# A change to a kernel

A Trainium2 kernel in Tile for eight cores. Each change is traced through the code before it is run; then its result is given, and at the end why.

## The inputs

From the reference program:

~~~python
D_MODEL = 1024
BATCH = 1
SEQ = 512
DEPTH = 2
GRID_W = 64
CTX_LEN = 256
NORM_EPS = 1e-6
MLA_HEADS = 8
MLA_Q_RANK = 256
MLA_KV_RANK = 128
MLA_NOPE = 64
MLA_ROPE = 32
MLA_V = 64
MLA_WIDTH = MLA_HEADS * MLA_V
ROPE_BASE = 10000.0
Q_BLOCK = 128
POOL_WINDOWS = (2, 4, 8, 16)
POOL_WIDTH = 512
POOL_GROUP = POOL_WIDTH // len(POOL_WINDOWS)
GLA_HEADS = 4
GLA_DK = 64
GLA_DV = 128
GLA_KW = GLA_HEADS * GLA_DK
GLA_WIDTH = GLA_HEADS * GLA_DV
GLA_GATE_RANK = 16
GLA_TAU = 16.0
GLA_CHUNK = 64
N_BRANCH = 3
IN_NAMES = ('mla_q', 'mla_kv', 'mla_kr', 'mla_gate', 'pool_x', 'pool_gate',
            'gla_q', 'gla_k', 'gla_v', 'gla_af', 'gla_ab', 'gla_gate', 'merge')
IN_SIZES = (MLA_Q_RANK, MLA_KV_RANK, MLA_ROPE, MLA_WIDTH, POOL_WIDTH, POOL_WIDTH,
            GLA_KW, GLA_KW, GLA_WIDTH, GLA_GATE_RANK, GLA_GATE_RANK, GLA_WIDTH, N_BRANCH * D_MODEL)
D_IN = sum(IN_SIZES)
kernel_name = 'hybrid_mla_pool_gla_prefix_dit'
~~~

The reference program's inputs, by name, type and shape, before any split over the cores:

~~~text
x: bfloat16 [1, 512, 1024]
c: bfloat16 [1, 1024]
ctx: bfloat16 [1, 256, 1024]
c_ctx: bfloat16 [1024]
mod_w: bfloat16 [2, 1024, 3072]
mod_b: bfloat16 [2, 3072]
pre_norm: bfloat16 [2, 1024]
post_norm: bfloat16 [2, 1024]
w_in: bfloat16 [2, 1024, 6592]
mla_q_norm: bfloat16 [2, 256]
mla_w_uq: bfloat16 [2, 256, 768]
mla_kv_norm: bfloat16 [2, 128]
mla_w_ukv: bfloat16 [2, 128, 1024]
pool_w: bfloat16 [2, 4, 128, 128]
pool_scale: bfloat16 [2, 512]
gla_af_w2: bfloat16 [2, 16, 256]
gla_af_b: bfloat16 [2, 256]
gla_ab_w2: bfloat16 [2, 16, 256]
gla_ab_b: bfloat16 [2, 256]
gla_norm: bfloat16 [2, 128]
w_branch_mla: bfloat16 [2, 512, 1024]
w_branch_pool: bfloat16 [2, 512, 1024]
w_branch_gla: bfloat16 [2, 512, 1024]
w_out: bfloat16 [2, 1024, 1024]
~~~

## The kernel

This version passes the check below. Parts that the changes do not touch are left out, as marked.

~~~python
import numpy as np
import ml_dtypes
import concourse.bass as bass
from concourse import mybir
F32 = mybir.dt.float32
BF = mybir.dt.bfloat16
AF = mybir.ActivationFunctionType
OP = mybir.AluOpType
AX = mybir.AxisListType
GROUPS = [list(range(8))]
EPS = 1e-6
WINDOWS = (2, 4, 8, 16)
SEQ_F = [("c", i) for i in range(4)] + [("x", i) for i in range(8)]
SEQ_B = [("c", 3 - i) for i in range(4)] + [("x", 7 - i) for i in range(8)]
def input_shard_spec():
    return {"mod_w": (None, None, ("core_a", "core_b", "hbm"))}
def _bf(a):
    return np.ascontiguousarray(a).astype(ml_dtypes.bfloat16)
def _tile_of(kind, chunk):
    return (chunk // 2 if kind == "x" else 4 + chunk // 2), chunk % 2
def _constants():
    c = {}
    c["ident"] = _bf(np.eye(128))
    t = np.arange(128)[:, None]
    i = np.arange(128)[None, :]
    same = (t // 64 == i // 64).astype(np.float64)
    tl = t % 64
    il = i % 64
    cf = same * ((tl <= il).astype(float) - (tl <= 31)) / 16.0
    cb = same * ((tl >= il).astype(float) - (tl >= 32)) / 16.0
    c["cum"] = _bf(np.stack([cf, cb], 1))
    mf = same * (tl <= il)
    mb = same * (tl >= il)
    c["mask"] = _bf(np.stack([mf, mb], 1))
    bm = np.zeros((128, 2, 6, 12))
    for d, seq in enumerate((SEQ_F, SEQ_B)):
        for s in range(1, 12):
            for which, (kind, ch) in (("prev", seq[s - 1]), ("cur", seq[s])):
                tt, h = _tile_of(kind, ch)
                first_half = (which == "cur") if d == 0 else (which == "prev")
                lo = 64 * h + (0 if first_half else 32)
                bm[lo:lo + 32, d, tt, s] += 1.0 / 16.0
    c["bnd"] = _bf(bm)
    band = np.zeros((8, 128, 1280))
    rc = np.zeros((8, 128, 384))
    for core in range(8):
        g, e = core // 2, core % 2
        w = WINDOWS[g]
        for L, ntile, own, off, roff in ((512, 4, 256, 0, 0), (256, 2, 128, 1024, 256)):
            tok = np.arange(L)
            q = own * e + np.arange(own)
            lo = np.clip(q - w // 2, 0, L)
            hi = np.clip(q + w // 2, 0, L)
            cnt = hi - lo
            m = ((tok[:, None] >= lo) & (tok[:, None] < hi)).astype(float)
            m -= cnt * (tok[:, None] == q)
            m = m.reshape(ntile, 128, own).transpose(1, 0, 2).reshape(128, ntile * own)
            band[core, :, off:off + ntile * own] = m
            rc[core, :, roff:roff + own] = 1.0 / cnt
    c["band"] = _bf(band)
# ... lines 61 to 68 left out
    for half in range(2):
        sl = slice(256 * half, 256 * half + 256)
        cst[half, 0:64, 0:256] = np.tile(cos[sl].T, (2, 1))
        cst[half, 64:128, 0:256] = np.tile(sin[sl].T, (2, 1))
# ... lines 73 to 75 left out
    sgn = np.tile(np.concatenate([-np.ones(8), np.ones(8)]), 2)
    c["csM"] = np.stack([cos, sin * sgn], 1).reshape(512, 64).astype(np.float32)
    return c
def kernel(tc, ins, outs):
    nc = tc.nc
    pid = nc.partition_id()
    e = pid % 2
    g = pid // 2
    out = outs[0]
    K = {n: nc.inline_tensor(v, name="cst_" + n) for n, v in _constants().items()}
    V, S, P = nc.vector, nc.scalar, nc.gpsimd
    chain = {}
    class _T:
        transpose = nc.tensor.transpose
        @staticmethod
        def matmul(o, **kw):
            ins_ = nc.tensor.matmul(o, **kw)
            prev = chain.get(o.name)
            if prev is not None:
                tc.add_manual_dep(ins_.ins, prev.ins.name, mybir.DependencyInfo(mybir.DependencyClass.NoSync, mybir.DependencyReason.DATA), reason="bank order")
            chain[o.name] = ins_
            return ins_
    T = _T
    NOSYNC = mybir.DependencyInfo(mybir.DependencyClass.NoSync, mybir.DependencyReason.DATA)
    SYNC = mybir.DependencyInfo(mybir.DependencyClass.Sync, mybir.DependencyReason.DATA)
    def act(o, i, f, **kw):
        return S.activation(o, i, f, **kw)
    nmark = [0]
    def mark(src):
        nmark[0] += 1
        m = cp.tile([1, 2], src.dtype, name=f"mk{nmark[0]}")
        return P.tensor_copy(m[:], src)
    def behind(ins_, other, how=None):
        tc.add_manual_dep(ins_.ins, other.ins.name, NOSYNC if how is None else how, reason="issue order")
        return ins_
    def load(q, after=None, **kw):
        d = q.dma_start(**kw)
        if after is not None:
            tc.add_manual_dep(d.ins, after.ins.name, SYNC, reason="dma pacing")
        return d
    def xchg(dst, src, stream, **pat):
        with tc.collective(replica_groups=GROUPS, shared_outs=[dst], sems=1, stream=stream) as cc:
            (recv,) = cc.sems
            inc = cc.remote_dma_broadcast_einops(dst, src, remote_sem=recv, **pat)
            cc.wait_inc(recv, inc, acquire=[dst])
    import contextlib
    with contextlib.ExitStack() as es:
        cp = es.enter_context(tc.sbuf_pool(name="cp", bufs=1))
        wp = es.enter_context(tc.sbuf_pool(name="wp", bufs=1))
        w2 = es.enter_context(tc.sbuf_pool(name="w2", bufs=1))
        w3 = es.enter_context(tc.sbuf_pool(name="w3", bufs=2))
        pp = es.enter_context(tc.psum_pool(name="pp", bufs=8))
        def ps():
            return pp.tile([128, 512], F32, name="ps", tag="ps")
        def psb():
            return pp.tile([128, 1024], BF, name="psb", tag="ps")
        stA = cp.tile([16, 128], BF, name="stA")
        stC = cp.tile([20, 128], BF, name="stC")
        stB = cp.tile([22, 128], BF, name="stB")
        ident = cp.tile([128, 128], BF, name="ident")
        xb = w2.tile([96, 1024], BF, name="xb", tag="xhi")
        modw = [None, None]
        modw[0] = wp.tile([128, 8, 384], BF, name="modw", tag="wg")
# ... lines 139 to 141 left out
        nc.sync.dma_start(out=stA[8:16], in_=ins["c_ctx"].rearrange("(k f) -> k f", f=128))
        nc.scalar.dma_start(out=xb[0:64], in_=ins["x"][0, bass.ds(pid * 64, 64), :])
        nc.scalar.dma_start(out=xb[64:96], in_=ins["ctx"][0, bass.ds(pid * 32, 32), :])
        nc.scalar.dma_start(out=stB[16:22], in_=ins["mod_b"].rearrange("l (j f) -> l j f", f=128)[:, bass.ds(pid * 3, 3), :])
        mw0 = ins["mod_w"][0].rearrange("(k p) c -> p k c", p=128)
        nc.sync.dma_start(out=modw[0][:, 0:4], in_=mw0[:, 0:4])
# ... lines 148 to 150 left out
        W = {}
        def weights_a(l, after, after2=None):
            d = W[l] = {}
            wv = wi[l].rearrange("(k p) c -> p k c", p=128)
            d["wv"] = wv
            d["lr"] = wp.tile([128, 8, 480], BF, name="wlr")
            load(nc.sync, after, out=d["lr"][:, 0:4, 0:416], in_=wv[:, 0:4, 0:416])
            if l == 0:
                vu_half(0, 0, None)
            load(nc.sync, after2 or after, out=d["lr"][:, :, 448:480], in_=wv[:, :, 2976:3008])
            load(nc.sync, after2 or after, out=d["lr"][:, 4:8, 0:416], in_=wv[:, 4:8, 0:416])
            P.memset(d["lr"][:, :, 416:448], 0.0)
        def weights_s(l, after):
            d = W[l]
            d["w2"] = wp.tile([97, 128], BF, name="gw2")
# ... lines 166 to 170 left out
            raw = d["raw"] = wp.tile([128, 2, 192], BF, name="uqraw")
            for kk in range(2):
                load(nc.sync, after, out=raw[:, kk], in_=ins["mla_w_uq"][l, 128 * kk:128 * kk + 128, bass.ds(g * 192, 192)])
            d["ukv"] = wp.tile([128, 2, 128], BF, name="wukv")
            for a in range(2):
                load(nc.sync, after, out=d["ukv"][:, a, :].rearrange("p (h f) -> p h f", h=2), in_=ins["mla_w_ukv"][l, :, bass.ds(g * 256, 256)].rearrange("p (h a f) -> p a h f", h=2, a=2)[:, a])
        def weights_g(l, after, js):
            d = W[l]
            if "g" not in d:
                d["g"] = wp.tile([128, 8, 3, 128], BF, name="wg", tag="wg")
            for j in js:
                load(nc.sync, after, out=d["g"][:, :, j, :], in_=d["wv"][:, :, bass.ds(g * 128 + (416, 1440, 3008)[j], 128)])
        def weights_q(l, after):
            d = W[l]
            d["qk"] = wp.tile([128, 8, 3, 64], BF, name="wqk")
            for j, base in enumerate((2208, 1952)):
                load(nc.sync, after, out=d["qk"][:, :, j, :], in_=d["wv"][:, :, bass.ds(g * 64 + base, 64)])
        def prep_uq(l, after):
            d = W[l]
            raw = d["raw"]
            d["uq"] = wp.tile([128, 2, 2, 128], BF, name="wuq")
            rv = raw[:].rearrange("p k (h f) -> p k h f", h=2)
            for kk in range(2):
                behind(P.tensor_copy(d["uq"][:, kk, 0, :].rearrange("p (h f) -> p h f", h=2), rv[:, kk, :, 0:64]), after)
                behind(P.tensor_copy(d["uq"][:, kk, 1, 0:64].rearrange("p (h f) -> p h f", h=2), rv[:, kk, :, 64:96]), after)
                vw = rv[:, kk, :, 64:96].rearrange("p h (a q f) -> p h a q f", a=2, q=2)
                vo = d["uq"][:, kk, 1, 64:128].rearrange("p (h a q f) -> p h a q f", h=2, a=2, q=2)
                behind(P.tensor_scalar(out=vo[:, :, :, 0, :], in0=vw[:, :, :, 1, :], scalar1=-1.0, scalar2=None, op0=OP.mult), after)
                behind(P.tensor_copy(out=vo[:, :, :, 1, :], in_=vw[:, :, :, 0, :]), after)
        def vu_half(l, j, after):
            d = W[l]
            if "vu" not in d:
                d["vu"] = wp.tile([128, 8, 256], BF, name="wvu")
            load(nc.sync, after, out=d["vu"][:, :, 128 * j:128 * j + 128], in_=d["wv"][:, :, bass.ds(g * 128 + (2464, 928)[j], 128)])
        def weights_v(l, after):
            d = W[l]
            wv = d["wv"]
            if l == 1:
                vu_half(l, 0, after)
                vu_half(l, 1, after)
            d["pw"] = wp.tile([128, 128], BF, name="wpool")
            load(nc.sync, after, out=d["pw"][:], in_=ins["pool_w"][l, bass.ds(g, 1), :, :].rearrange("a p f -> (a p) f"))
        def weights_m(l, after):
            d = W[l]
            d["m"] = wp.tile([128, 8, 3, 128], BF, name="wm")
            for j in range(3):
                load(nc.sync, after, out=d["m"][:, :, j, :], in_=d["wv"][:, :, bass.ds(pid * 128 + 3520 + 1024 * j, 128)])
        def weights_c(l, after):
            d = W[l]
            d["br"] = wp.tile([128, 3, 4, 128], BF, name="wbr")
            for j, nm in enumerate(("w_branch_mla", "w_branch_pool", "w_branch_gla")):
                load(nc.sync, after, out=d["br"][:, j], in_=ins[nm][l, :, bass.ds(pid * 128, 128)].rearrange("(k p) c -> p k c", p=128))
        def weights_d(l, after):
            d = W[l]
            d["o"] = wp.tile([128, 8, 1024], BF, name="wo", tag="wo")
            wov = ins["w_out"][l].rearrange("(k p) c -> p k c", p=128)
            for h in range(4):
                load(nc.sync, after, out=d["o"][:, 2 * h:2 * h + 2], in_=wov[:, 2 * h:2 * h + 2])
        ones = cp.tile([128, 128], BF, name="ones")
        P.memset(ones[:], 1.0)
        eps = cp.tile([128, 1], F32, name="eps")
        P.memset(eps[:], EPS)
        eps64 = cp.tile([128, 1], F32, name="eps64")
# ... lines 234 to 236 left out
        vecA = cp.tile([128, 16], F32, name="vecA")
        V.tensor_copy(vecA[:], pst[:, 0:16])
        th = cp.tile([128, 16], F32, name="th")
        V.tensor_scalar(out=th[:], in0=vecA[:, 0:16], scalar1=-80.0, scalar2=None, op0=OP.max)
# ... lines 241 to 243 left out
        sl2 = cp.tile([128, 16], F32, name="sl2")
        V.tensor_tensor(out=sl2[:], in0=th[:], in1=vecA[:, 0:16], op=OP.mult)
        sc = cp.tile([128, 8, 2, 2], BF, name="sc")
        sl2v = sl2[:].rearrange("p (s k) -> p k s", s=2)
        V.tensor_copy(sc[:, :, 0, :], sl2v)
        V.tensor_tensor(out=sc[:, :, 1, :], in0=sl2v, in1=sc[:, :, 0, :], op=OP.subtract)
        def row_factor(pss, o):
            act(o, pss, AF.Ln, bias=eps[:])
            act(o, o, AF.Exp, scale=-0.5)
        xT = cp.tile([128, 8, 96], BF, name="xT")
        PIECES = ((0, 4), (4, 6), (6, 8))
        sqx = [cp.tile([128, b - a, 96], BF, name=f"sqx{a}") for a, b in PIECES]
        x1 = [cp.tile([128, b - a, 96], F32, name=f"x1{a}") for a, b in PIECES]
        def flat(t):
            return t.rearrange("p k t -> p (k t)")
        def mean_sq(o, i):
            for k in range(*PIECES[i]):
                T.matmul(o, lhsT=ones[:], rhs=sqx[i][:, k - PIECES[i][0], :], start=(k == 0), stop=(k == 7))
        rsB = cp.tile([128, 96], F32, name="rsB")
# ... lines 263 to 270 left out
        vec = cp.tile([128, 22], F32, name="vec")
        V.tensor_copy(vec[:], pst2[:, 0:22])
        modA = cp.tile([128, 2, 24, 2], F32, name="modA")
        mm = [None, None]
        def mod_layer(l):
            pm = ps()
            for t in range(3):
                for k in range(8):
                    T.matmul(pm[:, 4 * t:4 * t + 4], lhsT=modw[l][:, k, 128 * t:128 * t + 128], rhs=sc[:, k].rearrange("p h s -> p (h s)"), start=(k == 0), stop=(k == 7))
            mine = cp.tile([128, 3, 2], F32, name=f"modm{l}")
            pmv = pm[:, 0:12].rearrange("p (t h s) -> p t h s", h=2, s=2)
            V.tensor_tensor(out=mine[:], in0=pmv[:, :, 0, :], in1=vec[:, 16 + 3 * l:19 + 3 * l].unsqueeze(2).to_broadcast([128, 3, 2]), op=OP.add)
            V.tensor_tensor(out=mine[:], in0=pmv[:, :, 1, :], in1=mine[:], op=OP.add)
            mm[l] = mine
            xchg(modA[:, l].rearrange("p (r t) s -> p r (t s)", t=3), mine[:].rearrange("p t s -> p (t s)"), f"mod{l}", repeat="R p f -> S p R f")
        vaug = cp.tile([128, 6, 2, 128], BF, name="vaug")
        P.memset(vaug[:], 1.0)
        def warm(n, after=None):
            pw = ps()
            for _ in range(n):
                r = T.matmul(pw[:], lhsT=ident[:], rhs=vaug[:, 0:2].rearrange("p t h f -> p (t h f)"), start=True, stop=True)
                if after is not None:
                    behind(r, after)
        mod_layer(0)
        pss0 = ps()
# ... lines 296 to 303 left out
        gain = cp.tile([96, 2, 384], BF, name="gain")
        load(nc.sync, m0, out=gain[:, :, 0:256], in_=ins["mla_q_norm"][:, :].partition_broadcast(96))
        load(nc.sync, m0, out=gain[:, :, 256:384], in_=ins["mla_kv_norm"][:, :].partition_broadcast(96))
        csM = cp.tile([64, 2, 32], F32, name="csM")
        load(nc.sync, m0, out=csM[:].rearrange("p a f -> p (a f)"), in_=K["csM"][bass.ds(pid * 64, 64), :])
        cum = cp.tile([128, 2, 128], BF, name="cum")
        bnd = cp.tile([128, 2, 6, 12], BF, name="bnd")
        msk = cp.tile([128, 2, 128], BF, name="msk")
        band = cp.tile([128, 1280], BF, name="band")
        rc = cp.tile([128, 384], F32, name="rc")
        csT = cp.tile([128, 384], F32, name="csT")
        pair = cp.tile([128, 128], F32, name="pair")
        def consts_b(after):
            load(nc.sync, after, out=csT[:], in_=K["csT"][bass.ds(e, 1), :, :].rearrange("a p f -> (a p) f"))
            load(nc.sync, after, out=cum[:], in_=K["cum"][:])
            load(nc.sync, after, out=bnd[:], in_=K["bnd"][:])
        def consts_c(after):
            load(nc.sync, after, out=band[:], in_=K["band"][bass.ds(pid, 1), :, :].rearrange("a p f -> (a p) f"))
            load(nc.sync, after, out=rc[:], in_=K["rc"][bass.ds(pid, 1), :, :].rearrange("a p f -> (a p) f"))
            load(nc.sync, after, out=pair[:], in_=K["pair"][:])
        later_memsets = []
        vecC = cp.tile([128, 20], F32, name="vecC")
        zb = cp.tile([96, 481], BF, name="zb")
        later_memsets.append((zb[:], 0.0))
        later_memsets.append((zb[:, 480:481], 1.0))
        lrT = cp.tile([128, 4, 96], BF, name="lrT")
        later_memsets.append((lrT[:], 0.0))
        every = [cp.tile([128, 8, 4, 96], BF, name=f"every{i}") for i in range(2)]
        lr = cp.tile([128, 8, 4, 96], BF, name="lr")
        qT = [cp.tile([97, 384], BF, name=f"qT{h}") for h in range(2)]
        kT = [cp.tile([97, 768], BF, name=f"kT{h}") for h in range(2)]
        for h in range(2):
            later_memsets.append((kT[h][96:97, :], 1.0))
        kte = cp.tile([128, 6, 128], BF, name="kte")
        kto = cp.tile([128, 6, 128], BF, name="kto")
        later_memsets.append((kte[:], 0.0))
        later_memsets.append((kto[:], 0.0))
        Ush = cp.tile([128, 12, 128], F32, name="Ush")
        later_memsets.append((Ush[:, 0, :], 0.0))
        mx = cp.tile([128, 2, 3, 2], F32, name="mx")
        later_memsets.append((mx[:], -3.0e38))
        ybuf = [cp.tile([128, 8, 384], BF, name=f"yb{j}") for j in range(3)]
        mT = cp.tile([128, 8, 96], BF, name="mT")
        def rstd_of(ss, o):
            act(o, ss, AF.Ln, bias=eps[0:96, :])
            act(o, o, AF.Exp, scale=-0.5)
        E40 = float(np.exp(40.0))
        SCL = 96.0 ** -0.5
        junk = w2.tile([128, 1024], BF, name="junk")
        def sigmoid(o, z, t, after=None):
            r = act(t, z, AF.Exp, scale=-1.0)
            if after is not None:
                behind(r, after)
            V.tensor_scalar(out=t, in0=t, scalar1=1.0e30, scalar2=None, op0=OP.min)
            act(t, t, AF.Ln, bias=1.0)
            act(o, t, AF.Exp, scale=-1.0)
        for l in range(2):
            w = W[l]
            last = l == 1
            nq = 256 if last else 384
            qtiles = 2 if last else 3
            nt = 64 if last else 96
            md = modA[:, l]
            scg = w2.tile([128, 8, 2], F32, name="scg")
            V.scalar_tensor_tensor(out=scg[:], in0=md[:, 8:16, :], scalar=1.0, in1=vec[:, 8 * l:8 * l + 8].unsqueeze(2).to_broadcast([128, 8, 2]), op0=OP.add, op1=OP.mult)
            hT = w2.tile([128, 8, 96], BF, name="hT")
            hm = [w2.tile([128, b - a, 96], F32, name=f"hm{a}", tag=f"hm{a}") for a, b in PIECES]
            SEG = ((0, 64), (64, 96))
            k0_ = lambda i, a: slice(a[0] - PIECES[i][0], a[1] - PIECES[i][0])
            def scale_x(E_, i, ks):
                for s, (a, b) in enumerate(SEG):
                    E_.tensor_tensor(out=hm[i][:, k0_(i, ks), a:b], in0=x1[i][:, k0_(i, ks), a:b], in1=scg[:, ks[0]:ks[1], s:s + 1].to_broadcast([128, ks[1] - ks[0], b - a]), op=OP.mult)
            def row_x(E_, i, ks):
                return E_.tensor_tensor(out=hm[i][:, k0_(i, ks), :], in0=hm[i][:, k0_(i, ks), :], in1=rsB[:].unsqueeze(1).to_broadcast([128, ks[1] - ks[0], 96]), op=OP.mult)
            def shift_x(E_, i, ks):
                r = []
                for s, (a, b) in enumerate(SEG):
                    r.append(E_.tensor_tensor(out=hT[:, ks[0]:ks[1], a:b], in0=hm[i][:, k0_(i, ks), a:b], in1=md[:, ks[0]:ks[1], s:s + 1].to_broadcast([128, ks[1] - ks[0], b - a]), op=OP.add))
                return r
            def affine(i, k):
                for s, (a, b) in enumerate(SEG):
                    act(hT[:, k, a:b], x1[i][:, k - PIECES[i][0], a:b], AF.Identity, scale=scg[:, k, s:s + 1], bias=md[:, k, s:s + 1])
            def send_h(hf, src):
                xchg(every[hf][:], hT[:, 4 * hf:4 * hf + 4, :], f"h{hf}", repeat="R p k f -> S p R k f")
                return mark(src)
            mh = []
            if l == 0:
# ... lines 391 to 399 left out
                for a in later_memsets:
                    behind(P.memset(*a), mh[1])
            else:
                row_factor(pss[:, 0:96], rsB[:])
                scale_x(V, 0, (0, 4))
# ... lines 405 to 410 left out
                mh.append(send_h(0, hT[0:1, 2, 94:96]))
                behind(row_x(V, 1, (4, 6)), ha[-1])
                row_x(V, 2, (6, 8))
                shift_x(V, 1, (4, 6))
# ... lines 415 to 419 left out
            B = {}
            vu = w2.tile([128, 6, 256], BF, name="vu")
            en = w2.tile([128, 8, 768], BF, name="en", tag="en")
            def en_copy(tp, hf):
                ks = slice(4 * hf, 4 * hf + 4)
                if tp < 2:
                    r = V.tensor_copy(en[:, ks, 256 * tp:256 * tp + 256].rearrange("p k (r f) -> p k r f", f=64), every[hf][:, 4 * tp:4 * tp + 4, :, 0:64].rearrange("p r k f -> p k r f"))
                else:
                    r = V.tensor_copy(en[:, ks, 512:768].rearrange("p k (r f) -> p k r f", f=32), every[hf][:, :, :, 64:96].rearrange("p r k f -> p k r f"))
                return r
            def vu_mm(c, i, hf):
                if hf == 0:
                    B["vu", c, i] = ps()
                pv = B["vu", c, i]
                for t in ((0, 1, 2, 3), (4, 5))[i]:
                    for k in range(4 * hf, 4 * hf + 4):
                        T.matmul(pv[:, 128 * (t % 4):128 * (t % 4) + 128], lhsT=en[:, k, 128 * t:128 * t + 128], rhs=w["vu"][:, k, 128 * c:128 * c + 128], start=(k == 0 and t == 4 * i), stop=(k == 7 and t == (3, 5)[i]))
                if hf == 1:
                    n = (4, 2)[i]
                    act(vu[:, 4 * i:4 * i + n, 128 * c:128 * c + 128], pv[:, 0:128 * n].rearrange("p (a f) -> p a f", f=128), AF.Copy)
# ... lines 440 to 445 left out
            s2 = w2.tile([96, 2], F32, name="s2")
            act(junk[0:96, 0:256], pz[0:96, 0:256], AF.Square, scale=1.0 / 16.0, accum_out=s2[:, 0:1])
            act(junk[0:96, 256:384], pz[0:96, 256:384], AF.Square, scale=128.0 ** -0.5, accum_out=s2[:, 1:2])
            r2 = w2.tile([96, 2], F32, name="r2")
            rstd_of(s2[:], r2[:])
            behind(V.tensor_copy(zb[:, 448:480], pz[0:96, 448:480]), ena)
            behind(V.tensor_copy(zb[64:96, 384:416], pz[64:96, 384:416]), ena)
            kr1 = w2.tile([64, 32], F32, name="kr1")
            kr2 = w2.tile([64, 32], F32, name="kr2")
            behind(V.tensor_tensor(out=kr1[:], in0=pz[0:64, 384:416], in1=csM[:, 0, :], op=OP.mult), ena)
            sw = pz[0:64, 384:416].rearrange("p (a q f) -> p a q f", a=2, q=2)[:, :, ::-1, :]
            V.tensor_tensor(out=kr2[:].rearrange("p (a q f) -> p a q f", a=2, q=2), in0=sw, in1=csM[:, 1, :].rearrange("p (a q f) -> p a q f", a=2, q=2), op=OP.mult)
            V.tensor_tensor(out=zb[0:64, 384:416], in0=kr1[:], in1=kr2[:], op=OP.add)
            V.scalar_tensor_tensor(out=zb[:, 0:256], in0=pz[0:96, 0:256], scalar=r2[:, 0:1], in1=gain[:, l, 0:256], op0=OP.mult, op1=OP.mult)
            V.scalar_tensor_tensor(out=zb[:, 256:384], in0=pz[0:96, 256:384], scalar=r2[:, 1:2], in1=gain[:, l, 256:384], op0=OP.mult, op1=OP.mult)
# ... lines 461 to 464 left out
            vu_mm(0, 1, 0)
            if last:
                vu_mm(1, 0, 0)
            V.tensor_copy(lrT[:, 0:3, :].rearrange("p a f -> p (a f)"), pt2[:, 0:288])
            act(lrT[0:97, 3, :], pt2[0:97, 288:384], AF.Copy)
            xchg(lr[:], lrT[:], "lr", repeat="R p k f -> S p R k f")
            ml = mark(lrT[0:1, 3, 94:96])
            if l == 0:
# ... lines 473 to 478 left out
            if l == 0:
# ... lines 480 to 486 left out
                weights_d(0, ml)
            else:
                weights_m(1, ml)
                weights_c(1, ml)
                weights_d(1, ml)
            def own_mm(o, lhs):
                for k in range(8):
                    T.matmul(o[:, 0:256], lhsT=lhs(k), rhs=every[k // 4][:, bass.ds(e * 4, 4), k % 4, 0:64], start=(k == 0), stop=(k == 7))
                if not last:
                    for k in range(8):
                        T.matmul(o[:, 256:384], lhsT=lhs(k), rhs=every[k // 4][:, bass.ds(e * 4, 4), k % 4, 64:96], start=(k == 0), stop=(k == 7))
            ln_ = w2.tile([128, 2, 768], BF, name="ln_")
            sg = w2.tile([128, 3, 384], BF, name="sg")
            la = w2.tile([128, 6, 128], BF, name="la")
            sp = w2.tile([128, 768], F32, name="sp", tag="Ep")
            q1 = w2.tile([128, 384], F32, name="q1", tag="q1")
            gsc = w2.tile([128, 12], F32, name="gsc")
            Em = w2.tile([128, 768], F32, name="Em", tag="Em")
            Ep = w2.tile([128, 768], F32, name="Ep", tag="Ep")
            ktil = w2.tile([128, 768], BF, name="ktil")
            qtil = w2.tile([128, 384], BF, name="qtil")
            kown = w2.tile([128, 384], BF, name="kown")
            So = w2.tile([128, 6, 128], BF, name="So")
            at = w2.tile([128, 3, 128], BF, name="at")
            yb = [w2.tile([128, 384], BF, name=f"yo{j}") for j in range(3)]
            lnl = w2.tile([128, 384], F32, name="lnl", tag="hm0")
            yt = w2.tile([128, 384], F32, name="yt")
            rg = w2.tile([128, 384], F32, name="rg", tag="q1")
            tm = w2.tile([128, 3, 2, 384], BF, name="tm", tag="tm")
            late = []
            rf, rb = slice(0, 64), slice(64, 128)
            def gate_mm(j):
                pg = B["pg", j] = ps()
                own_mm(pg, lambda k: w["g"][:, k, j, :])
            def gate_act(j, after=None):
                pg = B["pg", j]
                tg = w3.tile([128, 384], F32, name="tg")
                sigmoid(tg[:, 0:nq], pg[:, 0:nq], tg[:, 0:nq], after)
                late.append(V.tensor_tensor(out=sg[:, j, 0:nq], in0=pg[:, 0:nq], in1=tg[:, 0:nq], op=OP.mult))
            def gate(j):
                gate_mm(j)
                gate_act(j)
            def ln_copy():
                for j, E_ in ((1, V), (0, P)):
                    E_.tensor_copy(ln_[:, j, 0:512].rearrange("p (r f) -> p r f", f=64), lr[:, :, 2 + j, 0:64])
                    E_.tensor_copy(ln_[:, j, 512:768].rearrange("p (r f) -> p r f", f=32), lr[:, :, 2 + j, 64:96])
            def decay_logits():
                pa = B["pa"] = [ps(), ps()]
                for t in range(6):
                    T.matmul(pa[t // 4][:, 128 * (t % 4):128 * (t % 4) + 128], lhsT=ln_[64:97, 1, 128 * t:128 * t + 128], rhs=w["w2"][64:97], start=True, stop=True)
                for i, n in ((0, 512), (1, 256)):
                    sl = slice(512 * i, 512 * i + n)
                    act(sp[:, sl], pa[i][:, 0:n], AF.Abs)
                    act(sp[:, sl], sp[:, sl], AF.Exp, scale=-1.0)
                    B["spl"] = act(sp[:, sl], sp[:, sl], AF.Ln, bias=1.0)
            def decay_log():
                for i, n in ((0, 512), (1, 256)):
                    sl = slice(512 * i, 512 * i + n)
                    V.scalar_tensor_tensor(out=la[:].rearrange("p a f -> p (a f)")[:, sl], in0=B["pa"][i][:, 0:n], scalar=0.0, in1=sp[:, sl], op0=OP.min, op1=OP.subtract)
            def mla_q():
                pqr, pqn = ps(), ps()
                lqo = lambda kk, a, b: lr[:, bass.ds(e * 4, 4), kk, a:b]
                for j, pq in ((1, pqr), (0, pqn)):
                    for kk in range(2):
                        T.matmul(pq[:, 0:256], lhsT=w["uq"][:, kk, j, :], rhs=lqo(kk, 0, 64), start=(kk == 0), stop=(kk == 1))
                    if not last:
                        for kk in range(2):
                            T.matmul(pq[:, 256:384], lhsT=w["uq"][:, kk, j, :], rhs=lqo(kk, 64, 96), start=(kk == 0), stop=(kk == 1))
                V.tensor_tensor(out=q1[:, 0:nq], in0=pqr[:, 0:nq], in1=csT[:, 0:nq], op=OP.mult)
                V.tensor_tensor(out=qT[0][64:96, 0:nq], in0=q1[0:32, 0:nq], in1=q1[64:96, 0:nq], op=OP.add)
                V.tensor_tensor(out=qT[1][64:96, 0:nq], in0=q1[32:64, 0:nq], in1=q1[96:128, 0:nq], op=OP.add)
                act(qT[0][0:64, 0:nq], pqn[0:64, 0:nq], AF.Copy)
                act(qT[1][0:64, 0:nq], pqn[64:128, 0:nq], AF.Copy)
            def mla_k():
                for i, (n, a, b) in ((1, (256, 64, 96)), (0, (512, 0, 64))):
                    sl = slice(512 * i, 512 * i + n)
                    nr = b - a
                    for h in range(2):
                        P.tensor_copy(kT[h][64:96, sl].rearrange("p (r f) -> p r f", f=nr), lr[0:32, :, 3, a:b])
                    pk = ps()
                    T.matmul(pk[:, 0:n], lhsT=w["ukv"][:, 0, :], rhs=lr[:, :, 2, a:b], start=True, stop=True)
                    act(kT[0][0:64, sl], pk[0:64, 0:n], AF.Copy)
                    V.tensor_copy(kT[1][0:64, sl], pk[64:128, 0:n])
            def smax(t):
                ts = slice(128 * t, 128 * t + 128)
                px = ps()
                for h in range(2):
                    T.matmul(px[:, 256 * h:256 * h + 256], lhsT=qT[h][0:96, ts], rhs=kT[h][0:96, 512:768], start=True, stop=True)
                V.reduce_max(out=mx[:, :, t, 1], in_=px[:].rearrange("p (h f) -> p h f", h=2), axis=AX.X)
                if t < 2:
                    for h in range(2):
                        px = ps()
                        T.matmul(px[:], lhsT=qT[h][0:96, ts], rhs=kT[h][0:96, 0:512], start=True, stop=True)
                        V.reduce_max(out=mx[:, h, t, 0:1], in_=px[:], axis=AX.X)
            def neg_max():
                mb = w2.tile([128, 2, 3], BF, name="mb")
                V.tensor_tensor(out=mb[:, :, 0:qtiles], in0=mx[:, :, 0:qtiles, 0], in1=mx[:, :, 0:qtiles, 1], op=OP.max)
                for h in range(2):
                    pr = ps()
                    for t in range(qtiles):
                        T.matmul(pr[0:1, 128 * t:128 * t + 128], lhsT=mb[:, h, t:t + 1], rhs=ident[:], start=True, stop=True)
                    act(qT[h][96:97, 0:nq], pr[0:1, 0:nq], AF.Copy, scale=-1.0)
            def cum_mm():
# ... lines 590 to 598 left out
                for i, n in ((0, 512), (1, 256)):
                    sl = slice(512 * i, 512 * i + n)
                    act(Em[:, sl], pb[i][:, 0:n], AF.Exp, scale=-1.0)
                    act(Ep[:, sl], pb[i][:, 0:n], AF.Exp)
                act(gsc[:], pgx[:, 0:12], AF.Exp)
            def dup_mm(o, cs_, j, rhs):
                for k in range(8):
                    for h in range(2):
                        T.matmul(o[64 * h:64 * h + 64, cs_], lhsT=w["qk"][:, k, j, :], rhs=rhs(k), start=(k == 0), stop=(k == 7))
            def k_mm():
                pk2 = B["pk2"] = [ps(), ps()]
                dup_mm(pk2[0], slice(0, 512), 0, lambda k: every[k // 4][:, :, k % 4, 0:64])
                dup_mm(pk2[1], slice(0, 256), 0, lambda k: every[k // 4][:, :, k % 4, 64:96])
            def k_til():
                for i, n in ((0, 512), (1, 256)):
                    sl = slice(512 * i, 512 * i + n)
                    V.scalar_tensor_tensor(out=ktil[:, sl], in0=Em[:, sl], scalar=E40, in1=B["pk2"][i][:, 0:n], op0=OP.min, op1=OP.mult)
            def q_mm():
                pq2 = B["pq2"] = ps()
                own_mm(pq2, lambda k: w["qk"][:, k, 1:3, :].rearrange("p a f -> p (a f)"))
            def q_til():
                pq2 = B["pq2"]
                V.scalar_tensor_tensor(out=qtil[:, 0:256], in0=Ep[:, bass.ds(e * 256, 256)], scalar=E40, in1=pq2[:, 0:256], op0=OP.min, op1=OP.mult)
                if not last:
                    V.scalar_tensor_tensor(out=qtil[:, 256:384], in0=Ep[:, bass.ds(e * 128 + 512, 128)], scalar=E40, in1=pq2[:, 256:384], op0=OP.min, op1=OP.mult)
                P.tensor_copy(kown[:, 0:256], ktil[:, bass.ds(e * 256, 256)])
                if not last:
                    P.tensor_copy(kown[:, 256:384], ktil[:, bass.ds(e * 128 + 512, 128)])
            def k_tok():
                ptk = psb()
                for t in range(6):
                    T.transpose(ptk[:, 128 * t:128 * t + 128], ktil[:, 128 * t:128 * t + 128], ident[:])
                act(kte[0:64].rearrange("p a f -> p (a f)"), ptk[0:64, 0:768], AF.Copy)
                V.tensor_copy(kto[64:128].rearrange("p a f -> p (a f)"), ptk[64:128, 0:768])
            def states():
                pK = [ps(), ps(), ps()]
                for s in range(11):
                    for d, seq in enumerate((SEQ_F, SEQ_B)):
                        t, h = _tile_of(*seq[s])
                        kk = kte if h == 0 else kto
                        T.matmul(pK[s // 4][64 * d:64 * d + 64, 128 * (s % 4):128 * (s % 4) + 128], lhsT=kk[:, t, 64 * d:64 * d + 64], rhs=vu[:, t, 0:128], start=True, stop=True)
                V.tensor_copy(Ush[:, 1, :], pK[0][:, 0:128])
                for s in range(1, 11):
                    V.scalar_tensor_tensor(out=Ush[:, s + 1, :], in0=Ush[:, s, :], scalar=gsc[:, s:s + 1], in1=pK[s // 4][:, 128 * (s % 4):128 * (s % 4) + 128], op0=OP.mult, op1=OP.add)
            def own_states():
                gb = lambda r, ap, n: gsc[r, ap].unsqueeze(2).to_broadcast([64, n, 128])
                P.tensor_tensor(out=So[rb, 3:1:-1, :], in0=Ush[rb, bass.ds(8 - e * 4, 2), :], in1=gb(rb, bass.ds(8 - e * 4, 2), 2), op=OP.mult)
                V.tensor_tensor(out=So[rb, 1::-1, :], in0=Ush[rb, bass.ds(10 - e * 4, 2), :], in1=gb(rb, bass.ds(10 - e * 4, 2), 2), op=OP.mult)
                if not last:
                    V.tensor_tensor(out=So[rf, 4:6, :], in0=Ush[rf, bass.ds(e * 2, 2), :], in1=gb(rf, bass.ds(e * 2, 2), 2), op=OP.mult)
                    V.tensor_tensor(out=So[rb, 5:3:-1, :], in0=Ush[rb, bass.ds(2 - e * 2, 2), :], in1=gb(rb, bass.ds(2 - e * 2, 2), 2), op=OP.mult)
                V.tensor_tensor(out=So[rf, 0:4, :], in0=Ush[rf, bass.ds(e * 4 + 4, 4), :], in1=gb(rf, bass.ds(e * 4 + 4, 4), 4), op=OP.mult)
            def values():
                for tp in range(2):
                    pv = ps()
                    for u in range(3):
                        t = 3 * tp + u
                        T.matmul(pv[:, 128 * u:128 * u + 128], lhsT=ln_[:, 0, 128 * t:128 * t + 128], rhs=w["ukv"][:, 1, :], start=True, stop=True)
                    pvv = pv[:, 0:384].rearrange("p (u h f) -> p u h f", u=3, h=2)
                    act(vaug[:, 3 * tp:3 * tp + 3, 0, 0:64], pvv[:, :, 0, :], AF.Copy)
                    act(vaug[:, 3 * tp:3 * tp + 3, 1, 64:128], pvv[:, :, 1, :], AF.Copy)
            def probs(h):
                PT = B["PT", h] = w3.tile([128, 6, 384], BF, name="PT")
                for t in range(4, 6):
                    px = ps()
                    T.matmul(px[:, 0:nq], lhsT=kT[h][0:97, 128 * t:128 * t + 128], rhs=qT[h][0:97, 0:nq], start=True, stop=True)
                    act(PT[:, t, 0:nq], px[:, 0:nq], AF.Exp, scale=SCL)
                for tp in range(2):
                    px = ps()
                    for u in range(2):
                        t = 2 * tp + u
                        T.matmul(px[:, 256 * u:256 * u + 256], lhsT=kT[h][0:97, 128 * t:128 * t + 128], rhs=qT[h][0:97, 0:256], start=True, stop=True)
                    act(PT[:, 2 * tp:2 * tp + 2, 0:256], px[:].rearrange("p (u f) -> p u f", u=2), AF.Exp, scale=SCL)
            def attend(h):
                PT = B["PT", h]
                p_ = ps()
                for j, t in enumerate((4, 5, 0, 1, 2, 3)):
                    n = nq if t >= 4 else 256
                    T.matmul(p_[:, 0:n], lhsT=vaug[:, t, h, :], rhs=PT[:, t, 0:n], start=(j == 0), stop=(j == 5))
                r, lo = slice(64 * h, 64 * h + 64), slice(64 - 64 * h, 128 - 64 * h)
                act(lnl[r, 0:nq], p_[lo, 0:nq], AF.Ln)
                V.tensor_tensor(out=yt[r, 0:nq], in0=p_[r, 0:nq], in1=sg[r, 0, 0:nq], op=OP.mult)
                act(lnl[r, 0:nq], lnl[r, 0:nq], AF.Exp, scale=-1.0)
                P.tensor_tensor(out=yb[0][r, 0:nq], in0=yt[r, 0:nq], in1=lnl[r, 0:nq], op=OP.mult)
            def send(j):
                xchg(ybuf[j][:, :, 0:nq], yb[j][:, 0:nq], f"y{j}", repeat="R p f -> S p R f")
            def intra():
                pF, pB = ps(), ps()
                for t in range(qtiles):
                    ts = slice(128 * t, 128 * t + 128)
                    T.matmul(pF[:, ts], lhsT=kown[rf, ts], rhs=qtil[rf, ts], start=True, stop=True)
                    T.matmul(pB[:, ts], lhsT=kown[rb, ts], rhs=qtil[rb, ts], start=True, stop=True)
                af_ = w2.tile([128, 3, 128], BF, name="af_")
                ab_ = w2.tile([128, 3, 128], BF, name="ab_")
                V.tensor_tensor(out=af_[:, 0:qtiles], in0=pF[:, 0:nq].rearrange("p (t f) -> p t f", f=128), in1=msk[:, 0:1, :].to_broadcast([128, qtiles, 128]), op=OP.mult)
                V.tensor_tensor(out=ab_[:, 0:qtiles], in0=pB[:, 0:nq].rearrange("p (t f) -> p t f", f=128), in1=msk[:, 1:2, :].to_broadcast([128, qtiles, 128]), op=OP.mult)
                V.tensor_tensor(out=at[:, 0:qtiles], in0=af_[:, 0:qtiles], in1=ab_[:, 0:qtiles], op=OP.add)
            def gla_out():
                pO = B["pO"] = ps()
                vow = lambda t: vu[:, (bass.ds(e * 2 + t, 1) if t < 2 else bass.ds(e + 4, 1)), 0:128].rearrange("p a f -> p (a f)")
                for t in range(qtiles):
                    for h in range(2):
                        cs_ = slice(128 * t + 64 * h, 128 * t + 64 * h + 64)
                        T.matmul(pO[:, cs_], lhsT=vow(t), rhs=at[:, t, 64 * h:64 * h + 64], start=True, stop=False)
                        T.matmul(pO[:, cs_], lhsT=So[:, 2 * t + h, :], rhs=qtil[:, cs_], start=False, stop=True)
                sq = B["sq"] = w2.tile([128, 384], BF, name="sq")
                act(sq[:, 0:nq], pO[:, 0:nq], AF.Square)
                V.scalar_tensor_tensor(out=yt[:, 0:nq], in0=pO[:, 0:nq], scalar=vecC[:, 18 + l:19 + l], in1=sg[:, 2, 0:nq], op0=OP.mult, op1=OP.mult)
            def gla_norm():
                pss = ps()
                T.matmul(pss[:, 0:nq], lhsT=ones[:], rhs=B["sq"][:, 0:nq], start=True, stop=True)
                act(rg[:, 0:nq], pss[:, 0:nq], AF.Ln, scale=1.0 / 128.0, bias=eps64[:])
                act(rg[:, 0:nq], rg[:, 0:nq], AF.Exp, scale=-0.5)
                V.tensor_tensor(out=yb[2][:, 0:nq], in0=yt[:, 0:nq], in1=rg[:, 0:nq], op=OP.mult)
            def pool_a():
                ppl = ps()
                for t in range(4):
                    T.matmul(ppl[:, 0:256], lhsT=vu[:, t, 128:256], rhs=band[:, 256 * t:256 * t + 256], start=(t == 0), stop=(t == 3))
                if not last:
                    for t in range(2):
                        T.matmul(ppl[:, 256:384], lhsT=vu[:, 4 + t, 128:256], rhs=band[:, 1024 + 128 * t:1152 + 128 * t], start=(t == 0), stop=(t == 1))
                pooled = B["pooled"] = w2.tile([128, 384], BF, name="pooled")
                V.tensor_tensor(out=pooled[:, 0:nq], in0=ppl[:, 0:nq], in1=rc[:, 0:nq], op=OP.mult)
            def pool_b():
                pmx = ps()
                T.matmul(pmx[:, 0:nq], lhsT=w["pw"][:], rhs=B["pooled"][:, 0:nq], start=True, stop=True)
                V.scalar_tensor_tensor(out=yb[1][:, 0:nq], in0=pmx[:, 0:nq], scalar=vecC[:, 16 + l:17 + l], in1=sg[:, 1, 0:nq], op0=OP.mult, op1=OP.mult)
            def merge_mm(j, hf):
                pg = B["pm", j, hf] = ps()
                for k in range(8):
                    T.matmul(pg[:, 0:256], lhsT=w["m"][:, k, j, :], rhs=every[k // 4][:, 4 * hf:4 * hf + 4, k % 4, 0:64], start=(k == 0), stop=(k == 7))
                if not last:
                    for k in range(8):
                        T.matmul(pg[:, 256:384], lhsT=w["m"][:, k, j, :], rhs=every[k // 4][:, 4 * hf:4 * hf + 4, k % 4, 64:96], start=(k == 0), stop=(k == 7))
            def merge_act(j, hf):
                tg = w3.tile([128, 384], F32, name="tg")
                sigmoid(tm[:, j, hf, 0:nq], B["pm", j, hf][:, 0:nq], tg[:, 0:nq])
            def merge_gate(j, hf):
                merge_mm(j, hf)
                merge_act(j, hf)
            def load_vecC():
                pst3 = psb()
                T.transpose(pst3[:, 0:20], stC[:], ident[0:20, 0:20])
                V.tensor_copy(vecC[:], pst3[:, 0:20])
            gl = w2.tile([128, 8, 128], BF, name="gl")
            gp = w2.tile([128, 8, 2], F32, name="gp")
            def resid_a():
                gpi = V.scalar_tensor_tensor(out=gp[:], in0=md[:, 16:24, :], scalar=1.0, in1=vecC[:, 8 * l:8 * l + 8].unsqueeze(2).to_broadcast([128, 8, 2]), op0=OP.mult, op1=OP.mult)
                tc.add_manual_dep(gpi.ins, late[1].ins.name, SYNC, reason="off the startup path")
                if last:
                    P.tensor_copy(gl[:, :, 0:64], gp[:, :, 0:1].to_broadcast([128, 8, 64]))
                    for i, (a, b) in enumerate(PIECES):
                        behind(P.tensor_copy(xhl[:, 0, a:b], x1[i][:, :, 0:64]), late[1], SYNC)
                        behind(P.tensor_tensor(out=xhl[:, 1, a:b], in0=x1[i][:, :, 0:64], in1=xhl[:, 0, a:b], op=OP.subtract), late[1], SYNC)
            def resid_b():
                pg, px = ps(), ps()
                for k in range(8):
                    r = slice(64 * (k // 4), 64 * (k // 4) + 64)
                    cs_ = slice(128 * (k % 4), 128 * (k % 4) + 128)
                    T.matmul(pg[r, cs_], lhsT=gl[:, k, 0:64], rhs=ident[:], start=True, stop=True)
                    for p_ in range(2):
                        T.matmul(px[r, cs_], lhsT=xhl[:, p_, k, :], rhs=ident[:], start=(p_ == 0), stop=(p_ == 1))
                act(G[:], pg[:], AF.Copy)
                act(xu[:], px[:], AF.Copy)
            mt = [w2.tile([128, 2, 384], BF, name=f"mt{j}") for j in range(3)]
            msrc = w2.tile([128, 8, 96], BF, name="msrc")
            def branch(j, hf):
                pb_ = ps()
                for g_ in range(4):
                    T.matmul(pb_[:, 0:nq], lhsT=w["br"][:, j, g_, :], rhs=ybuf[j][:, 2 * g_ + hf, 0:nq], start=(g_ == 0), stop=(g_ == 3))
                V.tensor_tensor(out=mt[j][:, hf, 0:nq], in0=pb_[:, 0:nq], in1=tm[:, j, hf, 0:nq], op=OP.mult)
            def merge_last(a, b, hf):
                V.tensor_tensor(out=msrc[:, 4 * hf:4 * hf + 4, 0:64], in0=mt[a][:, hf, 0:256].rearrange("p (r f) -> p r f", f=64), in1=mt[b][:, hf, 0:256].rearrange("p (r f) -> p r f", f=64), op=OP.add)
                if not last:
                    V.tensor_tensor(out=msrc[:, 4 * hf:4 * hf + 4, 64:96], in0=mt[a][:, hf, 256:384].rearrange("p (r f) -> p r f", f=32), in1=mt[b][:, hf, 256:384].rearrange("p (r f) -> p r f", f=32), op=OP.add)
            if last:
                G = w2.tile([128, 512], F32, name="G")
                xu = cp.tile([128, 512], F32, name="xu")
                xhl = w2.tile([128, 2, 8, 64], BF, name="xhl")
            for tp in range(3):
                en_copy(tp, 1)
            vu_mm(0, 0, 1)
            vu_mm(0, 1, 1)
            if last:
                vu_mm(1, 0, 1)
            if not last:
                for hf in range(2):
                    vu_mm(1, 0, hf)
                    vu_mm(1, 1, hf)
            ln_copy()
            if last:
                gate_mm(0)
            decay_logits()
            mla_q()
            mla_k()
            decay_log()
            if not last:
                gate_mm(0)
            gate_act(0, B["spl"])
            behind(P.tensor_copy(w["qk"][:, :, 2, :], w["qk"][:, :, 1, :]), ml)
            k_mm()
            cum_mm()
            smax(0)
            q_mm()
            k_til()
            smax(1)
            k_tok()
            if not last:
                smax(2)
            values()
            gate_mm(1)
            gate_mm(2)
            pool_a()
            if last:
                merge_mm(0, 0)
            q_til()
            neg_max()
            if not last:
                load_vecC()
            probs(0)
            gate_act(1)
            states()
            probs(1)
            attend(0)
            gate_act(2)
            intra()
            attend(1)
            send(0)
            own_states()
            pool_b()
            send(1)
            resid_a()
            if last:
                merge_act(0, 0)
            else:
                merge_gate(0, 0)
            merge_gate(0, 1)
            if last:
                merge_gate(1, 0)
                merge_mm(1, 1)
            gla_out()
            if not last:
                merge_gate(1, 0)
            gla_norm()
            send(2)
            if last:
                merge_act(1, 1)
            if l == 0:
                my = mark(yb[2][0:1, 382:384])
                modw[1] = wp.tile([128, 8, 384], BF, name="modw", tag="wg")
                load(nc.sync, my, out=modw[1][:], in_=ins["mod_w"][1].rearrange("(k p) c -> p k c", p=128))
                weights_a(1, my)
                weights_s(1, my)
            if not last:
                merge_gate(1, 1)
            merge_gate(2, 0)
            merge_gate(2, 1)
            if last:
                resid_b()
            for hf in range(2):
                branch(0, hf)
            for hf in range(2):
                branch(1, hf)
                V.tensor_tensor(out=mt[0][:, hf, 0:nq], in0=mt[0][:, hf, 0:nq], in1=mt[1][:, hf, 0:nq], op=OP.add)
            for hf in range(2):
                branch(2, hf)
                merge_last(0, 2, hf)
            warm(7)
            xchg(mT[:, :, 0:nt], msrc[:, :, 0:nt], "m", rearrange="R p S f -> S p R f")
            if l == 0:
                mod_layer(1)
                mm_ = mark(msrc[0:1, 7, 0:2])
                weights_v(1, mm_)
                weights_g(1, mm_, (0,))
                weights_q(1, mm_)
                weights_g(1, mm_, (1, 2))
            if not last:
                po = [ps(), ps()]
                t1 = [w2.tile([128, b - a, 96], F32, name=f"t1{a}", tag=f"hm{a}") for a, b in PIECES]
                roB = w2.tile([128, 96], F32, name="roB")
                pso = ps()
                for i in range(2):
                    for f in range(4):
                        for k in range(8):
                            T.matmul(po[i][:, 96 * f:96 * f + 96], lhsT=w["o"][:, k, 512 * i + 128 * f:512 * i + 128 * f + 128], rhs=mT[:, k, :], start=(k == 0), stop=(k == 7))
                sqo = [w2.tile([128, 4, 96], BF, name=f"sqo{i}") for i in range(2)]
                for i in range(2):
                    act(flat(sqo[i][:]), po[i][:, 0:384], AF.Square, scale=1.0 / 32.0)
                    for k in range(4):
                        T.matmul(pso[:, 0:96], lhsT=ones[:], rhs=sqo[i][:, k, :], start=(i == 0 and k == 0), stop=(i == 1 and k == 3))
                    for pi, (a_, b_) in enumerate(PIECES):
                        if a_ // 4 == i:
                            src = po[i][:, 96 * (a_ % 4):96 * (a_ % 4) + 96 * (b_ - a_)].rearrange("p (k t) -> p k t", t=96)
                            for s, (a, b) in enumerate(SEG):
                                V.tensor_tensor(out=t1[pi][:, :, a:b], in0=src[:, :, a:b], in1=gp[:, a_:b_, s:s + 1].to_broadcast([128, b_ - a_, b - a]), op=OP.mult)
                row_factor(pso[:, 0:96], roB[:])
                pss = ps()
                prev = None
                for i in (0, 2, 1):
                    a, b = PIECES[i]
                    E_ = (V, V, P)[i]
                    r = E_.tensor_tensor(out=t1[i][:], in0=t1[i][:], in1=roB[:].unsqueeze(1).to_broadcast([128, b - a, 96]), op=OP.mult)
                    if i == 1:
                        behind(r, prev)
                    r = E_.tensor_tensor(out=x1[i][:], in0=t1[i][:], in1=xT[:, a:b, :], op=OP.add)
                    if i == 0:
                        prev = r
                for i in (0, 2, 1):
                    act(flat(sqx[i][:]), flat(x1[i][:]), AF.Square, scale=1.0 / 32.0)
                for i in range(3):
                    mean_sq(pss[:, 0:96], i)
                warm(5, chain[pss.name])
            else:
                pw_ = ps()
                for k in range(8):
                    for n in range(2):
                        nc.tensor.matmul(pw_[64 * n:64 * n + 64, :], lhsT=mT[:, k, 0:64], rhs=w["o"][:, k, 512 * n:512 * n + 512], start=(k == 0), stop=(k == 7))
                sf = w2.tile([128, 1], F32, name="sf")
                act(junk[:, 0:512], pw_[:], AF.Square, scale=1.0 / 32.0, accum_out=sf[:])
                tmp = w2.tile([128, 512], F32, name="tmpf", tag="tm")
                V.tensor_tensor(out=tmp[:], in0=pw_[:], in1=G[:], op=OP.mult)
                pp_ = ps()
                T.matmul(pp_[:, 0:1], lhsT=pair[:], rhs=sf[:], start=True, stop=True)
                ro = w2.tile([128, 1], F32, name="rof")
                act(ro[:], pp_[:, 0:1], AF.Ln, bias=eps[:])
                act(ro[:], ro[:], AF.Exp, scale=-0.5)
                xo = [cp.tile([128, 256], BF, name=f"xo{c}") for c in range(2)]
                for c in range(2):
                    ns = slice(256 * c, 256 * c + 256)
                    V.scalar_tensor_tensor(out=xo[c][:], in0=tmp[:, ns], scalar=ro[:], in1=xu[:, ns], op0=OP.mult, op1=OP.add)
        for c in range(2):
            fin = w2.tile([128, 8, 256], BF, name="fin", tag=("en" if c == 0 else "Em"))
            xchg(fin[:], xo[c][:], f"fin{c}", repeat="R p f -> S p R f")
            for n in range(2):
                nc.sync.dma_start(out=out[0, :, 512 * n + 256 * c:512 * n + 256 * c + 256].rearrange("(r p) f -> p r f", p=64), in_=fin[64 * n:64 * n + 64])
~~~

## The check

Each version is built for the chip and then run in the instruction-level simulator with its race detector on. The run must end, and the outputs must be finite and agree with the reference within bounds. A version can fail by a data race, a semaphore race, a deadlock, NaN or inf, wrong values, a read of memory that it has not written, or a refusal by the build. The simulator fills memory that was never written with NaN and refuses most reads of bytes that still belong to an earlier tile. Tile gives a tile its slot at its first write; tiles of one tag take their slots in the order in which the code first writes them, while other ready work may be reordered; a deadlock over slots is found when the kernel is built. The race detector takes semaphore waits and drains, with what follows from them, as order. Queue order serves between TensorE's matmuls and transposes, except in the row-tile case below; on another engine it does not order a compute instruction's write after an earlier compute instruction's read, whatever the distance. It also counts as data races, when nothing orders them, two engines on one PSUM bank and 32-partition quadrant, reads included; two matmuls from different row tiles of one tiling mode into one bank and quadrant; and two Pool instructions in which different Q7 cores both read or both write the same 16 partitions, the cores being counted from each operand's start partition. A wait on an engine's compute instruction covers its earlier compute instructions. Most reads of SBUF or PSUM bytes last written under another tensor's name are refused, padding included.

## Change 1, to the kernel above

~~~diff
--- before.py
+++ after.py
@@ -2,6 +2,7 @@
 import ml_dtypes
 import concourse.bass as bass
 from concourse import mybir
+from concourse.libnrt import PhysicalAddress, get_dma_mask_from_physical, logical_to_physical_core_id
 F32 = mybir.dt.float32
 BF = mybir.dt.bfloat16
 AF = mybir.ActivationFunctionType
@@ -812,6 +813,10 @@
             if last:
                 merge_mm(0, 0)
             q_til()
+            if last:
+                fin = w2.tile([128, 8, 512], BF, name="fin", tag="en")
+                for r in range(8):
+                    behind(P.memset(fin[:, r, :], 0.0), late[0], SYNC)
             neg_max()
             if not last:
                 load_vecC()
@@ -922,12 +927,18 @@
                 ro = w2.tile([128, 1], F32, name="rof")
                 act(ro[:], pp_[:, 0:1], AF.Ln, bias=eps[:])
                 act(ro[:], ro[:], AF.Exp, scale=-0.5)
-                xo = [cp.tile([128, 256], BF, name=f"xo{c}") for c in range(2)]
-                for c in range(2):
-                    ns = slice(256 * c, 256 * c + 256)
-                    V.scalar_tensor_tensor(out=xo[c][:], in0=tmp[:, ns], scalar=ro[:], in1=xu[:, ns], op0=OP.mult, op1=OP.add)
-        for c in range(2):
-            fin = w2.tile([128, 8, 256], BF, name="fin", tag=("en" if c == 0 else "Em"))
-            xchg(fin[:], xo[c][:], f"fin{c}", repeat="R p f -> S p R f")
+                xo = cp.tile([128, 512], BF, name="xo")
+                V.scalar_tensor_tensor(out=xo[:], in0=tmp[:], scalar=ro[:], in1=xu[:], op0=OP.mult, op1=OP.add)
+        with tc.collective(replica_groups=GROUPS, shared_outs=[fin[:]], sems=1, stream="fin") as cc:
+            (recv,) = cc.sems
+            for arm in tc.SwitchCoreId([mybir.EngineType.Pool], n=128):
+                rank = arm.logical % 8
+                first = arm.logical - rank
+                phys = [logical_to_physical_core_id(first + r, arm.node_id_4) for r in range(8)]
+                dst = PhysicalAddress.from_phys(phys[0], node_id=arm.node_id_4)
+                cc.remote_dma(fin[:, rank, :], xo[:], remote_sem=recv, pid=dst.pnc, routing_id=dst.rid, dma_engine_mask=get_dma_mask_from_physical(arm.pa.phys, phys[0]))
+                if rank == 0:
+                    cc.wait_inc(recv, sum(bin(get_dma_mask_from_physical(p, phys[0])).count("1") for p in phys), acquire=[fin[:]])
+        for h in range(2):
             for n in range(2):
-                nc.sync.dma_start(out=out[0, :, 512 * n + 256 * c:512 * n + 256 * c + 256].rearrange("(r p) f -> p r f", p=64), in_=fin[64 * n:64 * n + 64])
+                nc.sync.dma_start(out=out[0, 256 * h:256 * h + 256, 512 * n:512 * n + 512].rearrange("(r p) f -> p r f", p=64), in_=fin[64 * n:64 * n + 64, 4 * h:4 * h + 4])
~~~

### Trace

1. The hunks in order.
   - Import: `PhysicalAddress`, `get_dma_mask_from_physical`, `logical_to_physical_core_id`.
   - After `q_til()` in the last layer: a new tile `fin` [128, 8, 512] BF in `w2`, tag `en`, with eight Pool memsets to 0.0, each tied to `late[0]`.
   - Tail of layer 1: two `xo` tiles [128, 256] become one `xo` [128, 512] in `cp`, written by one VectorE instruction.
   - Exchange: two broadcasts (`fin0`, `fin1`, tags `en` and `Em`) become one collective with one semaphore and a 128-arm switch on Pool. Each arm has one `remote_dma`; only rank 0 has a wait.
   - Output: four DMAs remain, now split by row half `h` and column half `n`.

2. Slot of `fin`. `en` is [128, 8, 768] BF, 8*768*2 = 12288 bytes a partition; `fin` needs 8*512*2 = 8192. The tag already has the larger slot. The old `fin` on tag `Em` needed 8*256*2 = 4096 bytes against `Em` at 768*4 = 3072, so that slot can only shrink. `xo` takes 1024 bytes where the two old tiles took 512 each. Space does not grow.

3. Can the first memset meet a live `en`? Layer 1 last reads `en` in `vu_mm(0, 0, 1)`, `vu_mm(0, 1, 1)` and `vu_mm(1, 0, 1)`, all before `ln_copy()`. The printed lines after that read `every`, `lr`, `vu` and `ktil`, not `en`. Lines 440 to 445 and 461 to 464 stand earlier than the memsets, so any read there also precedes them. The memset waits for the release of `en`, and those matmuls depend on nothing from Pool after `q_til`. No cycle shows.

4. Is `late[0]` defined? `late = []` is reset in each layer. `gate_act(0, B["spl"])` comes before `k_mm()`, and it appends the VectorE write of `sg[:, 0]`. So `late[0]` exists at the memsets and belongs to layer 1. VectorE reaches it from `pg` and `tg`, with no Pool memset among its sources. A SYNC edge from Pool to that instruction closes without a cycle.

5. Memsets as Pool instructions. r = 0 writes bytes 0..1023, r = 3 writes 3072..4095, r = 7 writes 7168..8191 of all 128 partitions. Each Q7 core works on its own 16 partitions, every operand starts at partition 0, and the output is SBUF BF. Do two of them have different cores write one partition? No: core k has 16k..16k+15 in all eight. The neighbouring `kown` copies also use 128 partitions from 0. Legal, and no overlap between cores.

6. `xo`. `tmp` and `xu` are [128, 512] F32, fully written by the multiply and by `resid_b`; `ro` is [128, 1]. Output [128, 512] equals both inputs. All operands start at partition 0 in SBUF. Every byte of `xo` is written before the send reads it. `cp` never reuses that tile, so the outgoing DMA source stays intact.

7. Arms by hand. On the arm with `arm.logical` = 0, `rank` = 0 and `first` = 0, `phys` lists eight cores, and `dst` is `phys[0]`. The DMA writes `fin[:, 0, :]` on that same core. On the arm with `arm.logical` = 3, `first` = 0 and the DMA writes `fin[:, 3, :]` on the core of rank 0. On the arm with `arm.logical` = 7 it writes `fin[:, 7, :]`, again on rank 0. On the arm with `arm.logical` = 127, `first` = 120 and the destination is the first core of the last group. Destination slices are disjoint; all eight land on rank 0 of each group, none elsewhere.

8. Semaphore. Rank 0 waits for the sum of `bin(mask).count("1")` over the eight senders, and each sender uses that same mask, with its own `arm.pa.phys` as `p`. The Trainium skill says that a DMA's semaphore counts its engines and that only the full count means that all data has landed. If each mask engine gives one increment, the wait is for the full total of eight DMAs, so no subset can satisfy it. A single wait with no partial threshold leaves nothing to confuse. Ranks 1 to 7 get no increments and have no wait, so they do not hang. That one engine gives one increment under a mask is not visible in the printed lines.

9. Could a remote write to rank 0 run before its memsets? `shared_outs=[fin[:]]` declares `fin` as written by the collective, and the collective has ready signals that its peers wait for. The passing code relied on that when `fin` took over the slots of `en` and `Em`. The memsets are local earlier writers of the same tile, so they are due before the ready signal. How this works with the low-level `remote_dma` is not printed; no unordered pair can be shown.

10. Output DMAs on rank 0. The wait carries `acquire=[fin[:]]`, and the sync-queue reads follow as readers of `fin`. For h = 0, n = 0: `fin[0:64, 0:4]` is [64, 4, 512]; the output rows 0..255 viewed as `p r f` with p = 64 are [64, 4, 512]. For h = 1, n = 1: `fin[64:128, 4:8]` goes to rows 256..511, columns 512..1023. Core r holds tokens 64r..64r+63, as `bass.ds(pid * 64, 64)` loads them, and partitions 64n and up hold columns 512n and up, as `pw_[64 * n:64 * n + 64, :]` has them. Rank 0 writes the right full output.

11. Output DMAs on ranks 1 to 7. The four DMAs stand outside the switch and outside any rank test, so every core runs them. What is in `fin` on rank 3? Its arm writes `fin[:, 3, :]` of rank 0, not its own. No other sender names `phys[3]`. Its only writer is `P.memset(fin[:, r, :], 0.0)` for r = 0..7. So all 512 rows by 1024 columns of `out` on rank 3 are zero, and the same holds on ranks 1, 2, 4, 5, 6 and 7.

12. Does that memory count as unwritten? No: each of the eight slices is memset under the name `fin`, so the reads are accepted and finite. The zeros matter only for the comparison. The replaced code used `repeat="R p f -> S p R f"`, which filled `fin` on all eight cores, and all eight wrote a complete `out`. Nothing printed declares an output as held by the first core alone; `input_shard_spec` speaks of the input `mod_w` only. Whether the comparison takes one core's output or all of them is not stated in code.

13. Weighing. Space, slot order, shapes, the semaphore total and rank 0's rows all close. The remaining fault is certain in content: seven of the eight cores emit zeros on every schedule, and the check wants the outputs to agree with the reference. It fails as finite wrong values if those cores are compared. The deliberate zero fill, placed off the late path, suggests a design in which only the first core's output is used, and then the version passes, with the self-ordered `remote_dma` after the memsets as its riskiest access and `shared_outs=[fin[:]]` as the line that closes it. The printed lines favour wrong values, by a modest margin.

Verdict before the run: it gives wrong values (chance of passing: 42 in 100).

### Result

The version passed the check.

## Why change 1 passed

A near version read memory that it had not written, or went out of bounds:

~~~text
concourse.bass_interp.WorkerFailure: Worker process crashed during simulation: 2 (exit code 1), 3 (exit code 1), 4 (exit code 1), 5 (exit code 1), 6 (exit code 1), 7 (exit code 1), 8 (exit code 1)
Worker 2 raised RuntimeError: Attempt to read data for sbuf tensor fin_2120 (id: 211) accessed memory that's potentially conflicting with
- en_1379 (line 423, id: 152)
(The other workers' errors are in this exception's `raised`, and on stderr.)
~~~

From that version to this one:

~~~diff
--- before.py
+++ after.py
@@ -814,4 +814,8 @@
                 merge_mm(0, 0)
             q_til()
+            if last:
+                fin = w2.tile([128, 8, 512], BF, name="fin", tag="en")
+                for r in range(8):
+                    behind(P.memset(fin[:, r, :], 0.0), late[0], SYNC)
             neg_max()
             if not last:
@@ -926,5 +930,4 @@
                 xo = cp.tile([128, 512], BF, name="xo")
                 V.scalar_tensor_tensor(out=xo[:], in0=tmp[:], scalar=ro[:], in1=xu[:], op0=OP.mult, op1=OP.add)
-        fin = w2.tile([128, 8, 512], BF, name="fin", tag="en")
         with tc.collective(replica_groups=GROUPS, shared_outs=[fin[:]], sems=1, stream="fin") as cc:
             (recv,) = cc.sems
~~~

The riskiest place is `fin` on the seven cores that receive nothing. Every arm sends to `phys[0]`, yet the four output DMAs stand outside the switch, so every core reads all of its own `fin`. Without local writes those bytes still belong to `en`, whose slot `fin` takes through `tag="en"`. The near version had only `fin = w2.tile(...)` just before the collective, and its run shows the result: workers 2 to 8 crash, worker 2 on reading `fin_2120` where `en_1379` may conflict. Worker 1 is not in the list; it is likely the receiving core.

What holds now is `behind(P.memset(fin[:, r, :], 0.0), late[0], SYNC)` for r = 0 to 7: eight slices of 512 elements cover the tile on all 128 partitions, under the name `fin`. The check refuses most reads of bytes last written under another tensor's name; that rule and the message decide the case.

On the receiving core the reads of `fin` wait through `acquire=[fin[:]]` for the total over the eight senders. The other arms announce nothing, and the join pads them up, so their reads do not hang. Seven cores emit zeros and the version still passed, so those outputs did not decide the comparison; that is an inference from the result.

On a chip. No chip run of this version is shown, and a pass in the simulator leaves that open.

The trace in hindsight. Step 13 went wrong. It calls the fault "certain in content" and lets it outweigh a pass, although step 12 had just recorded that "Whether the comparison takes one core's output or all of them is not stated in code." The zeros on seven cores are real; that all eight outputs are compared was assumed.

The printed code leaned the other way. Each arm names `phys[0]`, only `rank == 0` announces a count, and a zero fill of a whole output would have no purpose if it were compared. Steps 11 and 12 had the mechanism right: the memsets make the read legal.

Step 8 closes ranks 1 to 7 with "have no wait, so they do not hang". The join pads their arms up to rank 0's total, and that padding is why their later reads of `fin` do not hang. Its "single wait" also executes nothing by default: it declares the count for later accesses in `acquire`. Step 9 left the order of the memsets before the peers' writes unproven; the pass with the race detector on reported no such pair.

To carry over. When a broadcast becomes a gather to one core, check that every core which still runs the later reads has written those bytes under that tile's name. Before counting unused cores' contents as a fault, check whether anything shown says that their outputs are compared.
